# A change to a kernel

A Trainium2 kernel in raw Bass. Each change is traced through the code before it is run; then its result is given, and at the end why.

## The inputs

From the reference program:

~~~python
D_MODEL = 1024
BATCH = 1
SEQ = 2048
DEPTH = 2
DEC_BATCH = 8
DEC_SEQ = 1
PAST_LEN = 4096
PAGE_SIZE = 128
HEAD_DIM = 64
GROUP_W = D_MODEL // 4
CONV_W = GROUP_W
CONV_K = 3
RWKV_W = GROUP_W
RWKV_HEADS = RWKV_W // HEAD_DIM
LORA_W = 64
LORA_A = 64
RWKV_SHIFT_W = 3 * RWKV_W + LORA_W + LORA_A
MLA_HEADS = GROUP_W // HEAD_DIM
Q_RANK = 256
KV_RANK = 128
NOPE_DIM = 64
ROPE_DIM = 32
V_DIM = HEAD_DIM
MLA_W = MLA_HEADS * V_DIM
N_MEM = 256
MEM_HEADS = 4
MEM_W = MEM_HEADS * HEAD_DIM
D_MIX = CONV_W + RWKV_W + MLA_W + MEM_W
IN_SPLITS = (CONV_W, CONV_W, CONV_W, CONV_W, RWKV_SHIFT_W, RWKV_W, Q_RANK, KV_RANK, ROPE_DIM, MLA_W, MEM_W, MEM_W)
D_IN = 4 * CONV_W + RWKV_SHIFT_W + RWKV_W + Q_RANK + KV_RANK + ROPE_DIM + MLA_W + 2 * MEM_W
RWKV_SPLITS = (RWKV_W, RWKV_W, RWKV_W, LORA_W, LORA_A)
Q_BLOCK = 128
RMS_EPS = 1e-6
LNX_EPS = 64e-5
ROPE_BASE = 10000.0
DECAY_SCALE = 0.6065306597
MLA_SCALE = (NOPE_DIM + ROPE_DIM) ** -0.5
NEG_INF = -1e30
~~~

The reference program's inputs, by name, type and shape:

~~~text
x_prompt: float32 [1, 2048, 1024]
x_sample: float32 [8, 1, 1024]
cache_ckv: float32 [2, 320, 128, 128]
cache_krope: float32 [2, 320, 128, 32]
cache_mem_k: float32 [2, 8, 256, 4, 64]
cache_mem_v: float32 [2, 8, 256, 4, 64]
state_conv: float32 [2, 8, 2, 256]
state_rwkv_shift: float32 [2, 8, 896]
state_rwkv: float32 [2, 8, 4, 64, 64]
page_table: int32 [8, 32]
mem_prompt: float32 [1, 256, 1024]
pre_norm_g: float32 [2, 1024]
post_norm_g: float32 [2, 1024]
w_in: float32 [2, 1024, 3360]
w_out: float32 [2, 1024, 1024]
conv_w: float32 [2, 3, 256]
rwkv_mu: float32 [2, 896]
rwkv_w0: float32 [2, 256]
rwkv_w2: float32 [2, 64, 256]
rwkv_a0: float32 [2, 256]
rwkv_a2: float32 [2, 64, 256]
rwkv_k_k: float32 [2, 256]
rwkv_k_a: float32 [2, 256]
rwkv_r_k: float32 [2, 4, 64]
rwkv_lnx_g: float32 [2, 256]
rwkv_lnx_b: float32 [2, 256]
mla_q_norm_g: float32 [2, 256]
mla_w_uq: float32 [2, 256, 384]
mla_kv_norm_g: float32 [2, 128]
mla_w_uk: float32 [2, 128, 4, 64]
mla_w_uv: float32 [2, 128, 4, 64]
mem_norm_g: float32 [2, 1024]
w_mem_k: float32 [2, 1024, 256]
w_mem_v: float32 [2, 1024, 256]
~~~

## The kernel

This version passes the check below. Parts that the changes do not touch are left out, as marked.

~~~python
from contextlib import ExitStack
import concourse.bass as bass
import numpy as np
from concourse import mybir
F32 = mybir.dt.float32
BF16 = mybir.dt.bfloat16
I32 = mybir.dt.int32
ALU = mybir.AluOpType
ACT = mybir.ActivationFunctionType
AX = mybir.AxisListType.X
MULT, ADD, SUB, POW, MAX, MIN = ALU.mult, ALU.add, ALU.subtract, ALU.pow, ALU.max, ALU.min
P = 128
# ... lines 13 to 17 left out
T = 256
# ... lines 19 to 22 left out
NH = 4
PAST, PAGE, NPHYS = 4096, 128, 320
NPG = PAST // PAGE
R, RD, NOPE = 128, 32, 64
# ... lines 27 to 52 left out
CONSTS = [("ident", 128), ("bones", 128), ("ones", 128), ("mgram", 192), ("m1t", 64), ("mlev", 6 * 64),
# ... lines 54 to 62 left out
def constants():
# ... lines 64 to 73 left out
    lev = [(lr // (2 * w) == lq // (2 * w)) & (lr % (2 * w) >= w) & (lq % (2 * w) < w) for w in (1, 2, 4, 8, 16, 32)]
    put("m1t", ((lq // 2 == lr // 2) & (lq % 2 == 1) & (lr % 2 == 0)) * 1.0)
    put("mlev", np.concatenate(lev, 1) * 1.0)
    put("id64", (r % 64 == np.arange(64)[None, :]) * 1.0)
    put("scan", np.broadcast_to((np.arange(T) % C != 0)[None, :] * 1.0, (P, T)))
# ... lines 79 to 83 left out
def rope_tables():
    half = RD // 2
    inv = np.power(np.float32(10000.0), (-np.arange(half, dtype=np.float32) / np.float32(half)))
# ... lines 87 to 107 left out
    def at(self, it, k):
        return it * self.n + (k + self.base)
def build_program(nc, a):
    ctx = ExitStack()
    with ctx:
# ... lines 113 to 157 left out
        XX = sb("XX", [P, NH, 2, P])
# ... lines 159 to 174 left out
        PP = [ctx.enter_context(nc.psum_tensor(f"bank{i}", [P, 512], F32)) for i in range(8)]
# ... lines 176 to 181 left out
        An = [flat3(OO)[:, i * 256:(i + 1) * 256].rearrange("p (h t) -> p h t", h=NH) for i in (0, 1)]
        Om = [flat3(OO)[:, i * 256:(i + 1) * 256].rearrange("p (h t) -> p h t", h=NH) for i in (2, 3)]
# ... lines 184 to 189 left out
        Qs = [flat4(PT)[:, i * 256:(i + 1) * 256].rearrange("p (h t) -> p h t", h=NH) for i in range(2)]
        XI = [flat4(XX)[:, i * 512:(i + 1) * 512].rearrange("p (k h t) -> p k h t", k=2, h=NH) for i in range(2)]
# ... lines 192 to 240 left out
        mlev = K("mlev").rearrange("p (a q) -> p a q", a=6)
        def bc(ap, shape):
            return ap.broadcast_to(shape)
# ... lines 244 to 308 left out
        s_qrd = sig("inverse_first_read", 10)
        s_xx = sig("inverse_second_product", 10)
        s_xxr = sig("inverse_updated", 10)
# ... lines 312 to 402 left out
        def _(sp):
# ... lines 404 to 408 left out
            for l in range(L):
# ... lines 410 to 444 left out
                put(postg[:, :], a["post_norm_g"][sl, :].broadcast_to([P, D]))
# ... lines 446 to 557 left out
        def _(pe):
            def mm(out, lhsT, rhs, start=True, stop=True):
                return pe.matmul(out, lhsT, rhs, start=start, stop=stop, skip_group_check=True)
# ... lines 561 to 613 left out
            def rest(B, n):
                for s in range(B.steps, B.steps + n):
                    if s < 16:
                        tile(B, 17 + s // 8, s % 8, s % 8 + 1)
                    elif s < 24:
                        h, t = (s - 16) // 2, s % 2
                        if s % 4 == 0:
                            pe.wait_ge(s_qn.h, s_qn.at(B.it, 1))
                            pe.wait_ge(s_pa.h, s_pa.at(B.ip, 18 + h // 2))
                        q = mm(PP[6 + h // 2][:, (h % 2) * T:(h % 2 + 1) * T], wuq[:, t, h, :], qd[:, t, :], t == 0, t == 1)
                        if s % 4 == 3:
                            q.then_inc(s_qp.h, 1)
                    elif s < 28:
                        h = s - 24
                        if h == 0:
                            pe.wait_ge(s_qpr.h, s_qpr.at(B.it, 1))
                        q = mm(PP[6][64 * (h % 2):64 * (h % 2) + 64, (h // 2) * T:(h // 2 + 1) * T], wukn[:, h * NOPE:(h + 1) * NOPE], ckr[:, :])
                        if h == 3:
                            q.then_inc(s_ql.h, 1)
                    elif s < 32:
                        j = (s - 28) // 2
                        if s == 28:
                            pe.wait_ge(s_qpr.h, s_qpr.at(B.it, 2))
                            pe.wait_ge(s_krr.h, s_krr.at(B.it, 1))
                        if s % 2 == 0:
                            tr(PP[7][:, j * P:(j + 1) * P], ckr[:, j * P:(j + 1) * P], P)
                        else:
                            q = tr(PP[7][:, T + j * RD:T + (j + 1) * RD], krr[:, j * P:(j + 1) * P], RD)
                        if s == 31:
                            q.then_inc(s_kr.h, 1)
                    elif s < 34:
                        if s == 32:
                            pe.wait_ge(s_qla.h, s_qla.at(B.it, 1))
                        q = mm(PP[6][:, (s - 32) * T:(s - 31) * T], ckr[:, (s - 32) * P:(s - 31) * P], wuv[:, :])
                        if s == 33:
                            q.then_inc(s_kr.h, 1)
                    else:
                        tile(B, 19 + (s - 34) // 8, (s - 34) % 8, (s - 34) % 8 + 1)
                B.steps += n
# ... lines 653 to 666 left out
                                  pr[r0:r0 + 64, 6, 1:1 + B.n])
                last.then_inc(s_lo.h, 1)
            def key_norms(B):
                pe.wait_ge(s_sq.h, s_sq.at(B.it, 1))
                mm(halves(6, B.n), bones, T2[:, :, 0:B.n]).then_inc(s_sqd.h, 1)
            def latent_norms(B):
                pe.wait_ge(s_sq.h, s_sq.at(B.it, 2))
                mm(PP[7][:, 0:B.n], ones, sqn[:, 0, 0:B.n])
                mm(PP[7][:, T:T + B.n], ones, sqn[:, 1, 0:B.n], True, False)
                mm(PP[7][:, T:T + B.n], ones, sqn[:, 2, 0:B.n], False, True).then_inc(s_sqd.h, 1)
            def bonus(B):
                pe.wait_ge(s_sq.h, s_sq.at(B.it, 3))
                mm(halves(3 if B.prompt else 6, B.n), bones, T2[:, :, 0:B.n]).then_inc(s_sqd.h, 1)
            def queries(B):
                n = B.n
                pe.wait_ge(s_qn.h, s_qn.at(B.it, 1))
                pe.wait_ge(s_lor.h, s_lor.at(B.it, 1))
                for h in range(NH):
                    for t in range(2):
                        last = mm(PP[4 + h // 2][:, (h % 2) * T:(h % 2) * T + n], wuq[:, t, h, :],
                                  qd[:, t, 0:n], t == 0, t == 1)
                last.then_inc(s_qp.h, 2)
            def latent_queries(B):
                n = B.n
                pe.wait_ge(s_bor.h, s_bor.at(B.it, 1))
                pe.wait_ge(s_qpr.h, s_qpr.at(B.it, 2))
                pe.wait_ge(s_qlr.h, s_qlr.at(B.l, 1))
                for h in range(NH):
                    last = mm(PP[4 + h // 2][:, (h % 2) * T:(h % 2) * T + n], wukT[:, h, :], Q96[0:NOPE, h, 0:n])
                last.then_inc(s_ql.h, 1)
            def latents(B):
                w = min(B.n, P)
                pe.wait_ge(s_qla.h, s_qla.at(B.it, 1))
                pe.wait_ge(s_krr.h, s_krr.at(B.it, 1))
                for j in range(B.tiles):
                    tr(PP[5][0:w, j * P:j * P + P], ckr[:, j * P:j * P + w], P)
                    last = tr(PP[6][0:w, j * RD:(j + 1) * RD], krr[:, j * P:j * P + w], RD)
                last.then_inc(s_kr.h, 2)
            def rwkv_chunks(B):
                ip = B.ip
                pe.wait_ge(s_pa.h, s_pa.at(ip, 15))
                bonus(B)
                pe.wait_ge(s_rt.h, s_rt.at(B.it, 1))
                def natural(j):
                    if j:
                        pe.wait_ge(s_ntr.h, s_ntr.at(ip, 2))
                        pe.wait_ge(s_anr.h, s_anr.at(ip, 1))
                    for p in range(2):
                        for i, src in enumerate((pr[:, 4 + p, 1 + j * P:1 + (j + 1) * P], Kt[:, p, j * P:(j + 1) * P],
                                                 Bp[:, p, j * P:(j + 1) * P])):
                            tr(PP[4 + p][:, i * P:(i + 1) * P], src, P)
                    for p in range(2):
                        for c in range(2):
                            for h in range(2):
                                o = 3 * P + p * 64
                                last = mm(PP[4 + h][half(c), o:o + 64], KR[half(h), p, j, 0, half(c)], Bp[half(h), p, tok(j, c)])
# ... lines 723 to 728 stand in the diff
                    for p in range(2):
                        for col, src in ((0, Bp), (P, Kt)):
                            for c in range(2):
                                for h in range(2):
                                    last = mm(PP[2 * j + h][half(c), p * T + col:p * T + col + P], src[half(h), p, tok(j, c)],
                                              KR[half(h), p, j, :, half(c)])
                    last.then_inc(s_gr.h, 1)
                def first_product(lev, j):
                    pe.wait_ge(s_om.h, s_om.at(ip, lev * 2 + j + 1))
                    if lev == 0:
                        pe.wait_ge(s_gm.h, s_gm.at(ip, j + 1))
# ... lines 740 to 751 stand in the diff
                                for c in range(2):
                                    o = T + j * P + p * 64
                                    mm(PP[1 + 2 * h][half(c), o:o + 64], gram[j][half(c), 2 * p + h, 1, :],
                                       nats[j][half(c), p, 0, half(h)], j == 0 and p == 0, False)
                def second_product(lev, j):
# ... lines 757 to 770 stand in the diff
                rest(B, 4)
                pe.wait_ge(s_bor.h, s_bor.at(B.it, 1))
                grams(1)
                rest(B, 4)
                natural(1)
                rest(B, 12)
# ... lines 777 to 785 stand in the diff
                for j in range(2):
                    for c in range(2):
                        n = j * 2 + c
                        if n == 0:
                            pe.wait_ge(s_xxr.h, s_xxr.at(ip, 9))
                        else:
                            pe.wait_ge(s_sur.h, s_sur.at(ip, n))
                        for p in range(2):
                            for h in range(2):
                                o = T + j * P + p * 64
                                last = mm(PP[1 + 2 * h][half(c), o:o + 64], KR[half(h), p, j, 0, half(c)], BD[half(h), p, :], False, True)
                        last.then_inc(s_x0.h, 1)
                        if n == 1:
                            pe.wait_ge(s_xxr.h, s_xxr.at(ip, 10))
                        if j:
                            pe.wait_ge(s_yr.h, s_yr.at(ip, c + 1))
                        for p in range(2):
                            for h in range(2):
                                mm(PP[4 + c][half(h), p * 64:(p + 1) * 64], BD[half(h), p, :], KR[half(h), p, j, 1, half(c)], p == 0, False)
                        for p in range(2):
                            for h in range(2):
                                mm(PP[2][half(h), p * 64:(p + 1) * 64], nats[j][half(c), p, 1, half(h)], nats[j][half(c), p, 0, half(h)], p == 0, False)
                        rest(B, 2)
                        pe.wait_ge(s_x0r.h, s_x0r.at(ip, n + 1))
                        for p in range(2):
                            for h in range(2):
                                last = mm(PP[0][half(c), p * P + 64 * h:p * P + 64 * h + 64], XI[j][half(c), 0, 2 * p + h, :], X0[half(c), p, half(h)])
                        last.then_inc(s_sa.h, 1)
                        rest(B, 2)
                        pe.wait_ge(s_sar.h, s_sar.at(ip, n + 1))
                        for p in range(2):
                            for h in range(2):
                                last = mm(PP[2][half(h), p * 64:(p + 1) * 64], nats[j][half(c), p, 2, half(h)], SA[half(c), p, half(h)], False, True)
                        last.then_inc(s_su.h, 1)
                        for p in range(2):
                            for h in range(2):
                                o = PP[4 + c][half(h), p * 64:(p + 1) * 64]
                                mm(o, nats[j][half(c), p, 0, half(h)], gram[j][half(c), 2 * p + h, 2, :], False, False)
                                last = mm(o, SA[half(c), p, half(h)], gram[j][half(c), 2 * p + h, 0, :], False, True)
                        last.then_inc(s_y.h, 1)
                        rest(B, 2)
                rest(B, 82 - B.steps)
            def attention(B, l, m, e):
                n0, n = steps_before(l, m, e), 8 * (m + 1)
                def scores(c):
                    _, kc, p, j, h = chunk_of(c, m)
                    w = chunk_width(B, c, m)
                    mm(PP[score_bank(c)][:, 0:w], Q96[:, 2 * p + h, j * P:(j + 1) * P],
                       keysT[:, 2 * p + h, kc * KC:kc * KC + w]).then_inc(s_as.h, 1)
                def turn(c):
                    pe.wait_ge(s_ae.h, n0 + c + 1)
                    if c >= 2:
                        pe.wait_ge(s_ar[chunk_of(c - 2, m)[4]].h, n0 // 2 + copies_of(c - 2, m) + 1)
                    for i in range(chunk_width(B, c, m) // P):
                        last = tr(PP[2 + c % 2][:, i * P:(i + 1) * P], Sm[:, c % 2, i * P:(i + 1) * P], P)
                    last.then_inc(s_at.h, 1)
                def values(x):
                    c = (2 * (x // (m + 1)) + 1) * (m + 1) + x % (m + 1)
                    _, kc, p, j, _ = chunk_of(c, m)
                    pe.wait_ge(s_ar[0].h, n0 // 2 + x + 1)
                    pe.wait_ge(s_ar[1].h, n0 // 2 + x + 1)
                    even, odd = PTe[(2 * p + j) % 2][x % (m + 1)], PTo[x % 4]
                    k = chunk_width(B, c, m) // P
                    o = slice((2 * p + j) * P, (2 * p + j + 1) * P)
                    for i in range(k):
                        first, final = x % (m + 1) == 0 and i == 0, x % (m + 1) == m and i == k - 1
                        v = vals[:, kc * 4 + i, 2 * p * HD:(2 * p + 2) * HD]
                        mm(PP[4][0:HD, o], v[:, 0:HD], even[:, i // 2, i % 2, :], first, final)
                        last = mm(PP[4][HD:P, o], v[:, HD:P], odd[:, i, :], first, final)
                    last.then_inc(s_av.h, 1)
                pe.wait_ge(s_kvd.h, s_kvd.at(B.it, 1))
                pe.wait_ge(s_krt.h, s_krt.at(B.ip, 2))
                pe.wait_ge(s_pa.h, s_pa.at(B.ip, NTILES - 2))
                pe.wait_ge(s_yr.h, s_yr.at(B.ip, 4))
                for c in range(5):
                    scores(c)
                for c in range(n):
                    turn(c)
# ... lines 864 to 886 left out
            def memory_scores(B, j):
                J = slice(j * P, (j + 1) * P)
                for h in range(2):
                    q = slice(64 * h, 64 * h + 64)
# ... lines 891 to 975 left out
            def decode(n, slot):
# ... lines 977 to 989 left out
                def rotary(half):
                    if half == 0:
# ... lines 992 to 995 left out
                    for i in range(4):
                        last = tr(PP[6][:, i * P:(i + 1) * P], krg[:, (4 * half + i) * P:(4 * half + i + 1) * P], P)
                    last.then_inc(s_dt.h, 1)
                def scores(half):
                    pe.wait_ge(s_dtr.h, s_dtr.at(n, 10 if half else 5))
                    out = [PP[7][32 * j:32 * j + 32, half * P:(half + 1) * P] for j in range(4)]
# ... lines 1002 to 1004 left out
                    for j in range(4):
                        last = mm(out[j], QRz[:, b, :], krT[half][:, j * P:(j + 1) * P], False, True)
# ... lines 1007 to 1041 left out
                elif slot == 7:
                    pe.wait_ge(s_dsr.h, s_dsr.at(n, 1))
                    for half in range(2):
                        last = tr(PP[6][:, half * P:(half + 1) * P], dS[:, half * P:(half + 1) * P], P)
# ... lines 1046 to 1112 left out
        def _(v):
            def drain():
                v.drain()
            def scalars(ap, n):
                return ap.unsqueeze(2).broadcast_to([ap.shape[0], ap.shape[1], n])
# ... lines 1118 to 1140 left out
            def shift(B, a0, a1, seen):
# ... lines 1142 to 1145 left out
                if B.prompt:
                    v.tensor_copy(halo[:, a0:a1], pr[:, a0:a1, n:n + 1].rearrange("p a o -> p (a o)"))
                    v.tensor_tensor(d, pr[:, a0:a1, 0:n], cur, SUB)
                else:
                    v.tensor_copy(raw[:, a0:a1, :], cur)
                    v.tensor_tensor(d, shs[:, a0:a1, 0:n], cur, SUB)
# ... lines 1152 to 1159 left out
            def rwkv_prepare(B):
# ... lines 1161 to 1181 left out
                if B.prompt:
# ... lines 1183 to 1185 left out
                    last = v.tensor_tensor(T3[:, :, :], Ls[:, :, :], sw[:, :, :], SUB)
# ... lines 1187 to 1268 left out
            def rotary(B, part):
                cos, sin = (cs[NOPE:NOPE + RD, i:i + 1, :].broadcast_to([RD, NH, T]) for i in range(2))
# ... lines 1271 to 1277 left out
                v.tensor_scalar(keysT[NOPE:NOPE + RD, :, bass.ds(B.tok, T)], krr[:, :].unsqueeze(1).broadcast_to([RD, NH, T]), 1.0, None, MULT)\
                    .then_inc(s_kvd.h, 1)
            def convolution(B, part):
                if part < 2:
                    convolve(T, [[u[:, p, 0:T], u[:, p, 1:1 + T]] for p in range(2)], (part,))
                    return
                v.tensor_copy(u[:, :, 0:2], u[:, :, T:T + 2])
                seen_tiles(B, 19)
                v.tensor_tensor(mix[:, 0:2, :], mix[:, 0:2, :], T3[:, :, :], MULT)
                v.wait_ge(s_ge.h, s_ge.at(B.ip, 1))
                v.scalar_tensor_tensor(sw[:, :, :], sw[:, :, :], 1.0, aa[:, :, :], ADD, MULT)
                drain()
                v.scalar_tensor_tensor(mix[:, 0:2, :], mix[:, 0:2, :], 0.5, sw[:, :, :], MULT, MULT)
            def gate(B, i, g):
                x = mix[:, 2 + 2 * i:4 + 2 * i, :]
                v.wait_ge(s_ge.h, s_ge.at(B.ip, i + 2))
                v.scalar_tensor_tensor(x, g[:, :, :], 1.0, x, ADD, MULT)
            def rotate_queries(B):
                n = B.n
                cos, sin = (cs[0:RD, i:i + 1, 0:n].broadcast_to([RD, NH, n]) for i in range(2))
                v.wait_ge(s_qp.h, s_qp.at(B.it, 2))
                tmp, qs = OT[0:RD, :, 0:n], qr[0:RD, :, 0:n]
                for i in range(2):
                    H = slice(2 * i, 2 * i + 2)
                    q = [PP[4 + i][a0:a0 + RD, :].rearrange("p (a t) -> p a t", a=2)[:, :, 0:n] for a0 in (NOPE, NOPE + RD)]
                    v.tensor_tensor(qs[:, H, :], q[0], cos[:, H, :], MULT)
                    v.tensor_tensor(tmp[:, H, :], q[1], sin[:, H, :], MULT)
                drain()
                v.tensor_tensor(qr2[:, :, :], qs, tmp, ADD).then_inc(s_qlr.h, 1)
            def rotate_keys(B):
                n = B.n
                v.wait_ge(s_cs.h, s_cs.at(B.it, 32))
                v.tensor_tensor(krp[:, 0:n], krp[:, 0:n], cs[0:RD, 1, 0:n], MULT)
                v.tensor_tensor(krr[:, 0:n], krr[:, 0:n], cs[0:RD, 0, 0:n], MULT)
                drain()
                v.tensor_tensor(krr[:, 0:n], krr[:, 0:n], krp[:, 0:n], ADD).then_inc(s_krr.h, 1)
            def store_latents(B):
                v.wait_ge(s_kr.h, s_kr.at(B.it, 1))
                v.tensor_copy(st[:, 47:48], st[:, 46:47]).then_inc(s_kvd.h, 1)
                drain()
            def rwkv_chunks(B):
                ip = B.ip
                def level_block(lev, j):
                    if lev:
                        v.wait_ge(s_q.h, s_q.at(ip, (lev - 1) * 2 + j + 1))
                    v.tensor_tensor(Om[j], An[j], mlev[:, lev + 1:lev + 2, :].broadcast_to([P, NH, 64]), MULT).then_inc(s_om.h, 1)
                for j in range(2):
                    v.wait_ge(s_gr.h, s_gr.at(ip, j + 1))
                    for h in range(2):
                        g4 = PP[2 * j + h][:, :].rearrange("p (a k t) -> p a k t", a=2, k=4)
                        v.tensor_tensor(XI[j][:, 0, h:h + 3:2, :], g4[:, :, 0, :], K("m1t").unsqueeze(1).broadcast_to([P, 2, 64]), MULT)
                        last = v.tensor_tensor(gram[j][:, h:h + 3:2, :, :], g4[:, :, 1:4, :],
                                               mgram.unsqueeze(1).broadcast_to([P, 2, 3, 64]), MULT)
                    last.then_inc(s_gm.h, 1)
                    if j == 0:
                        bonus(B)
                    v.wait_ge(s_ntr.h, s_ntr.at(ip, 2 * j + 2))
                    for h in range(2):
# ... lines 1336 to 1342 stand in the diff
                    level_block(0, j)
                    if j == 0:
                        convolution_input(B)
                        latents(B)
                for lev in range(5):
                    if lev < 4:
                        for j in range(2):
                            level_block(lev + 1, j)
                    if lev < 2:
                        convolution(B, lev)
                    elif lev < 4:
# ... lines 1354 to 1362 stand in the diff
                        Q = slice(64 * c, 64 * c + 64)
                        n = j * 2 + c
                        t = j * P + c * 64 + 63
                        v.tensor_tensor(Sd[:, :, :], BD[:, :, :], eP[:, :, t:t + 1].broadcast_to([P, 2, HD]), MULT)
                        v.wait_ge(s_x0.h, s_x0.at(ip, n + 1))
                        for h in range(2):
                            o = T + j * P
                            last = v.tensor_copy(X0[Q, :, 64 * h:64 * h + 64], PP[1 + 2 * h][Q, o:o + P].rearrange("p (a t) -> p a t", a=2))
                        last.then_inc(s_x0r.h, 1)
                        if n == 1:
                            convolution(B, 2)
                        elif n == 3:
                            gate(B, 0, Ls)
                        v.wait_ge(s_sa.h, s_sa.at(ip, n + 1))
                        v.tensor_scalar(SA[Q, :, :], PP[0][Q, 0:T].rearrange("p (a t) -> p a t", a=2), -1.0, None, MULT).then_inc(s_sar.h, 1)
                        drain()
                        v.wait_ge(s_su.h, s_su.at(ip, n + 1))
                        for p in range(2):
                            last = v.scalar_tensor_tensor(BD[:, p, :], PP[2][:, p * HD:(p + 1) * HD], eP[:, p, t:t + 1], Sd[:, p, :], MULT, ADD)
                        last.then_inc(s_sur.h, 1)
                        drain()
            def centre(B):
                n = B.n
                y = yy[:, :, 0:n]
                v.wait_ge(s_lm.h, s_lm.at(B.it, 1))
                v.scalar_tensor_tensor(y, halves(2, n), -1.0 / HD, y, MULT, ADD)
                drain()
                if B.prompt:
                    v.wait_ge(s_av.h, pairs_done(B) + s_av.base)
                v.tensor_tensor(T2[:, :, 0:n], y, y, MULT).then_inc(s_lc.h, 1)
            def variance(B):
                n = B.n
                v.wait_ge(s_lv.h, s_lv.at(B.it, 1))
                v.tensor_scalar(T1[:, :, 0:n], halves(2, n), 1.0 / HD, LN_EPS, MULT, ADD).then_inc(s_rw.h, 1)
            def rwkv_finish(B):
                n = B.n
                y, t = yy[:, :, 0:n], T1[:, :, 0:n]
                v.wait_ge(s_rd.h, s_rd.at(B.it, 2))
                v.reciprocal(t, t)
                drain()
                v.tensor_tensor(y, y, t, MULT)
                drain()
                for p in range(2):
                    v.tensor_scalar(yy[:, p, 0:n], yy[:, p, 0:n], V("lg", p), V("lb", p), MULT, ADD)
                drain()
                v.tensor_tensor(y, y, bon[:, :, 0:n], ADD)
                drain()
                v.scalar_tensor_tensor(mx(B)[:, 2:4, 0:n], mx(B)[:, 2:4, 0:n], 0.5, y, MULT, MULT).then_inc(s_lvr.h, 1)
            def attention(B, l, m, e):
                n0, n = steps_before(l, m, e), 8 * (m + 1)
                def masked_max(c):
                    row, kc, _, _, _ = chunk_of(c, m)
                    w, bank = chunk_width(B, c, m), PP[score_bank(c)]
                    v.wait_ge(s_as.h, n0 + c + 1)
                    if kc == m:
                        v.tensor_tensor(bank[:, w - P:w], bank[:, w - P:w], fmask[:, :], ADD)
# ... lines 1419 to 1466 left out
            def residual(B):
# ... lines 1468 to 1470 left out
                for j in range(B.tiles):
# ... lines 1472 to 1477 left out
                    for i in range(2):
                        q = slice(i * 512, (i + 1) * 512)
# ... lines 1480 to 1487 left out
            def spread(vec3, sig_out, l, i):
# ... lines 1489 to 1491 left out
                for a_ in range(2):
                    last = v.tensor_tensor(e4[:, :, a_, :], vec3[:, a_, :].unsqueeze(2).broadcast_to([P, NS, 64]),
                                           K("id64").unsqueeze(1).broadcast_to([P, NS, 64]), MULT)
                last.then_inc(sig_out.h, 1)
            def sample_rwkv(l):
# ... lines 1497 to 1501 left out
                for i in range(5):
# ... lines 1503 to 1505 left out
                    for q in range(2):
# ... lines 1507 to 1516 left out
                        elif i == 2:
                            v.tensor_tensor(w_, rows, scalars(sab[:, 8 * q:8 * q + 8], 64), MULT)
                            drain()
                            v.tensor_tensor(SD[:, 8 * q:8 * q + 8, :], SD[:, 8 * q:8 * q + 8, :], w_, SUB)
                        elif i == 3:
                            for b in range(4):
                                vb = pr[:, 4:6, 1 + 4 * q + b:2 + 4 * q + b].broadcast_to([P, 2, 64])
# ... lines 1524 to 1536 left out
            def sample_queries(l):
# ... lines 1538 to 1540 left out
                v.tensor_tensor(f(T1f[:, 0:32]), ql[:, :, 0:n], ckr[:, 0:n].unsqueeze(1).broadcast_to([P, NH, n]), MULT)
                v.tensor_tensor(f(T3f[0:RD, 0:32]), qr2[:, :, 0:n], krr[:, 0:n].unsqueeze(1).broadcast_to([RD, NH, n]), MULT)\
# ... lines 1543 to 1549 left out
            def decode_operands(n):
                b = n % NS
                v.tensor_copy(QLd, ql[:, :, b].unsqueeze(1).broadcast_to([P, 4, NH]))
                v.tensor_tensor(X0[:, :, :], smq[:, :, b:b + 1].broadcast_to([P, 2, P]), ident.unsqueeze(1).broadcast_to([P, 2, P]), MULT)\
                    .then_inc(s_qe.h, 1)
            def decode_memory_scores(n):
                v.wait_ge(s_dml.h, s_dml.at(n, 32))
                v.wait_ge(s_qbr.h, s_qbr.at(n, 1))
                v.tensor_tensor(dmt, dmk[:, :, :], flat3(SA).unsqueeze(1).broadcast_to([P, 2, 256]), MULT)
# ... lines 1559 to 1569 left out
            def decode_shift(n):
# ... lines 1571 to 1577 left out
                v.tensor_tensor(sd[:, 32:36], sns[:, b, :], PP[7][:, 400:404], SUB)
                v.tensor_tensor(sd[:, 40:48].rearrange("p (t h) -> p t h", t=2), sd[:, 64:72].rearrange("p (t h) -> p t h", t=2),
                                PP[7][:, 404:408].unsqueeze(1).broadcast_to([P, 2, NH]), SUB).then_inc(s_dm2.h, 1)
            def decode_finish(n):
# ... lines 1582 to 1584 left out
                v.tensor_tensor(fin[:, 4:8], sd[:, 48:52], sck[:, b:b + 1].broadcast_to([P, NH]), MULT)
# ... lines 1586 to 1594 left out
            def sample_memory(l):
                v.reciprocal(msum[:, :, :, :].rearrange("p b a h -> p (b a h)"), msum[:, :, :, :].rearrange("p b a h -> p (b a h)"))
                drain()
                for h in range(2):
                    H = slice(64 * h, 64 * h + 64)
# ... lines 1600 to 1701 left out
        def _(act):
# ... lines 1703 to 1709 left out
            for l in range(L):
# ... lines 1711 to 1739 left out
                def tile_cols(j):
                    return slice(j * P, (j + 1) * P)
                def take_tile(B, t, o):
# ... lines 1743 to 1745 left out
                    if B.ns:
                        act.activation(sproj[0:f, t, :], PP[bank][0:f, T:T + NS], ACT.Copy)
                    if f == 64:
                        act.activation(krp[:, :], PP[bank][RD:2 * RD, 0:T], ACT.Copy)
                    act.activation(o, PP[bank][0:o.shape[0], 0:T], ACT.Copy).then_inc(s_pa.h, 1)
                def begin(B):
# ... lines 1752 to 1754 left out
                    def take(name):
                        for t, (g, i, c, f) in enumerate(TILES):
# ... lines 1757 to 1768 left out
                            else:
                                if f == 64:
                                    act.activation(krp[:, 0:n], sproj[RD:2 * RD, t, :], ACT.Copy)
                                act.activation(o, sproj[0:o.shape[0], t, :], ACT.Copy).then_inc(s_pas.h, 1)
# ... lines 1773 to 1798 left out
                    else:
                        last = act.activation(eN[:, :, 0:n], Ls[:, :, 0:n], ACT.Copy)
# ... lines 1801 to 1809 left out
                    for i in range(2):
                        last = act.activation(Q96[0:NOPE, 2 * i:2 * i + 2, 0:n], halves(4 + i, n, NOPE), ACT.Copy)
                    last.then_inc(s_qpr.h, 2)
                    act.wait_ge(s_ql.h, s_ql.at(it, 1))
                    for i in range(2):
                        last = act.activation(ql[:, 2 * i:2 * i + 2, :], halves(4 + i, n), ACT.Copy)
# ... lines 1816 to 1819 left out
                    act.activation(cko[0:n, :], PP[5][0:n, 0:P], ACT.Copy)
                    act.activation(kro[0:n, 0, :], PP[6][0:n, 0:RD], ACT.Copy).then_inc(s_coe.h, 1)
# ... lines 1822 to 1824 left out
                def decode(n, t):
                    def keys(g, order):
                        act.wait_ge(s_dt.h, s_dt.at(n, order))
                        act.activation(kTs[g % 4], PP[4 + g % 2][:, :], ACT.Copy).then_inc(s_dtr.h, 1)
                    def rotary(half, order):
                        act.wait_ge(s_dt.h, s_dt.at(n, order))
                        act.activation(krT[half], PP[6][:, :], ACT.Copy).then_inc(s_dtr.h, 1)
# ... lines 1832 to 1837 left out
                    elif t == 3:
                        rotary(0, 5)
                        act.wait_ge(s_qb.h, s_qb.at(n, 1))
                        act.activation(flat3(SA), PP[7][:, 0:256], ACT.Copy).then_inc(s_qbr.h, 1)
                    elif t == 5:
                        act.wait_ge(s_ds.h, s_ds.at(n, 1))
                        keys(4, 6)
                        keys(5, 7)
                        rotary(1, 8)
                        keys(6, 9)
                        keys(7, 10)
                    elif t == 6:
                        act.wait_ge(s_ds.h, s_ds.at(n, 2))
                        act.activation(dS, PP[7][:, 0:2 * P], ACT.Copy).then_inc(s_dsr.h, 1)
                    elif t == 9:
                        act.wait_ge(s_dm2.h, s_dm2.at(n, 1))
                        sc = PP[6][:, 0:2 * P].rearrange("p (g x) -> p g x", x=32)
                        pb = Pb.rearrange("p (g c h) -> p g c h", g=8, h=NH)
                        for h in range(NH):
                            act.activation(pb[:, :, :, h], sc[:, :, h:16:NH], ACT.Exp, bias=sd[:, 28 + h:29 + h], scale=MLA_SCALE,
                                           accum_out=sd[:, 52 + h:53 + h])
                        act.activation(sd[:, 48:52], sd[:, 32:36], ACT.Exp, scale=MLA_SCALE)
                        act.activation(sd[:, 56:64], sd[:, 40:48], ACT.Exp, scale=MEM_SCALE).then_inc(s_dxe.h, 1)
                    elif t == 10:
                        act.wait_ge(s_dv.h, s_dv.at(n, 1))
                        for j in range(4):
                            last = act.activation(dav4[32 * j:32 * j + NH, :], PP[7][32 * j:32 * j + NH, 256:384], ACT.Copy)
                        last.then_inc(s_dvc.h, 1)
                def finish(B):
                    it, w = B.ot, min(B.n, P)
                    act.wait_ge(s_wou.h, s_wou.at(it, KD))
                    for j in range(B.tiles):
                        for i in range(2):
                            last = act.activation(junk[0:w, (2 * j + i) * 512:(2 * j + i + 1) * 512], PP[4 + 2 * j + i][0:w, :], ACT.Square,
                                                  accum_out=st[0:w, 8 + 2 * j + i:9 + 2 * j + i])
                    last.then_inc(s_os.h, 1)
                    if not B.prompt:
                        act.wait_ge(s_of.h, s_of.at(it, 1))
                        act.dma_start(xres[sn, S:S + NS, :].rearrange("a p d -> p (a d)"), xin[0:NS, 0, :]).then_inc(s_od.h, 16)
                def variance_root(B):
                    act.wait_ge(s_rw.h, s_rw.at(B.it, 2))
                    act.activation(T1[:, :, 0:B.n], T1[:, :, 0:B.n], ACT.Sqrt).then_inc(s_rd.h, 1)
                def block(B, m, e):
                    ip = B.ip
                    begin(B)
                    take_tile(B, 15, u[:, 0, 2:2 + T])
                    take_tile(B, 16, u[:, 1, 2:2 + T])
                    def natural(j):
                        act.wait_ge(s_nt.h, s_nt.at(ip, j + 1))
                        for p in range(2):
                            act.activation(nats[j][:, p, :, :], PP[4 + p][:, 0:3 * P].rearrange("p (a t) -> p a t", t=P), ACT.Copy).then_inc(s_ntr.h, 1)
                    def queries(i):
                        act.wait_ge(s_qp.h, s_qp.at(B.it, i + 1))
                        H = slice(2 * i, 2 * i + 2)
                        x = PP[6 + i][:, :].rearrange("p (a t) -> p a t", a=2)
                        act.activation(Q96[0:NOPE, H, :], x[0:NOPE], ACT.Copy)
                        act.activation(qr[NOPE:NOPE + RD, H, :], x[NOPE:NOPE + RD], ACT.Copy)
                        act.activation(Q96[NOPE:NOPE + RD, H, :], x[NOPE + RD:P], ACT.Copy).then_inc(s_qpr.h, 1)
                    def level(lev):
                        for j in range(2):
# ... lines 1898 to 1904 stand in the diff
                            act.wait_ge(s_cv.h, s_cv.at(ip, 1))
                        act.activation(yy[:, :, n * 64:(n + 1) * 64], PP[4 + n % 2][:, 0:P].rearrange("p (a t) -> p a t", a=2), ACT.Copy).then_inc(s_yr.h, 1)
                    def gate(x, g):
                        act.drain()
                        act.activation(g[:, :, :], x, ACT.Tanh, scale=0.5).then_inc(s_ge.h, 1)
                    natural(0)
                    take_tile(B, 17, mix[:, 0, :])
                    natural(1)
                    take_tile(B, 18, mix[:, 1, :])
                    if B.block == 1:
                        act.wait_ge(s_sts.h, s_sts.at(l, s_sts.n))
                    queries(0)
                    level(0)
                    queries(1)
                    level(1)
                    act.wait_ge(s_ql.h, s_ql.at(B.it, 1))
                    for h in range(2):
                        last = act.activation(keysT[0:NOPE, h:h + 3:2, bass.ds(B.tok, T)],
                                              PP[6][64 * h:64 * h + 64, :].rearrange("p (a t) -> p a t", a=2), ACT.Copy)
                    last.then_inc(s_qla.h, 1)
                    act.wait_ge(s_kr.h, s_kr.at(B.it, 1))
                    act.wait_ge(s_co.h, s_co.at(B.it, 0))
                    act.activation(ckvN, PP[7][:, 0:T].rearrange("p (a t) -> p a t", a=2), ACT.Copy)
                    act.activation(kro[:, :, :], PP[7][:, T:T + 2 * RD].rearrange("p (a t) -> p a t", a=2), ACT.Copy).then_inc(s_krt.h, 1)
                    act.wait_ge(s_krt.h, s_krt.at(ip, 1))
                    for out, src in ((a["ckv"], ckvN), (a["krope"], kro[:, :, :])):
                        act.dma_start(out[sl, bass.ds(B.tok, T), :].rearrange("a (t p) c -> p (a t) c", p=P), src).then_inc(s_co.h, 16)
                    level(2)
                    act.wait_ge(s_kr.h, s_kr.at(B.it, 2))
                    act.activation(vals[:, bass.ds(B.block * 2, 2), :], PP[6][:, :].rearrange("p (a t) -> p a t", a=2), ACT.Copy).then_inc(s_krt.h, 1)
                    level(3)
                    take_tile(B, 19, aa[:, 0, :])
                    level(4)
                    take_tile(B, 20, aa[:, 1, :])
                    gate(aa[:, :, :], sw)
                    if B.turns:
                        sum_squares(B.px + 1)
                    rwkv_out(0)
                    take_tile(B, 21, mix[:, 2, :])
                    rwkv_out(1)
                    take_tile(B, 22, mix[:, 3, :])
                    gate(mix[:, 2:4, :], Ls)
                    rwkv_out(2)
                    if B.turns:
                        act.wait_ge(s_sur.h, s_sur.at(ip, 2))
                        normalise(B.px + 1, 0)
                    rwkv_out(3)
                    take_tile(B, 23, mix[:, 4, :])
                    take_tile(B, 24, mix[:, 5, :])
                    gate(mix[:, 4:6, :], Kt)
                    n0 = steps_before(l, m, e)
                    def probs(c):
                        row, kc, _, _, _ = chunk_of(c, m)
                        w = chunk_width(B, c, m)
                        act.wait_ge(s_an.h, s_an.at(ip, row + 1))
                        if c >= 2:
# ... lines 1961 to 1963 left out
                    def take(c):
# ... lines 1965 to 1967 left out
                        if h:
                            if x >= 4:
                                act.wait_ge(s_av.h, n0 // 2 + x - 3 + s_av.base)
                            act.activation(PTo[x % 4][:, 0:k, :], PP[2 + c % 2][:, 0:k * P].rearrange("p (a t) -> p a t", a=k), ACT.Copy)\
# ... lines 1972 to 1976 left out
                        if k == 1:
                            last = act.activation(o[:, 0, 0, :], PP[2 + c % 2][:, 0:P], ACT.Copy)
                        elif k == 3:
                            act.activation(o[:, 0, :, :], q[:, 0:2, :], ACT.Copy)
                            last = act.activation(o[:, 1, 0, :], q[:, 2, :], ACT.Copy)
                        else:
                            last = act.activation(o[:, 0:k // 2, :, :], q.rearrange("p (a b) t -> p a b t", b=2), ACT.Copy)
# ... lines 1984 to 1997 left out
                    for j in range(2):
                        act.wait_ge(s_mt.h, s_mt.at(ip, j + 1))
                        for q in range(2):
                            last = act.activation(PTm[j][:, q, :, :], PP[6 * j + q][:, :].rearrange("p (a t) -> p a t", a=4), ACT.Copy)
# ... lines 2002 to 2036 left out
                take_h(px, 0, slice(T, T + NS), 2)
# ... lines 2038 to 2046 left out
        def _(pool):
# ... lines 2048 to 2059 left out
            def root(want, done, it, n, ap, k=1):
                pool.wait_ge(want.h, want.at(it, n))
                half = mhalf[0:ap.shape[0], :]
                if len(ap.shape) == 3:
                    half = half.unsqueeze(2)
                pool.tensor_tensor(ap, ap, half.broadcast_to(list(ap.shape)), POW).then_inc(done.h, k)
# ... lines 2066 to 2140 left out
~~~

## The check

Each version is built for the chip and then run in the instruction-level simulator with its race detector on. The run must end, and the outputs must be finite and agree with the reference within bounds. A version can fail by a data race, a semaphore race, a deadlock, NaN or inf, wrong values, a read of memory that it has not written, or a refusal by the build. The simulator fills memory that was never written with NaN and refuses most reads of bytes that still belong to an earlier tile.

## Change 1, to the kernel above

~~~diff
--- before.py
+++ after.py
@@ -723,6 +723,8 @@
                     last.then_inc(s_nt.h, 1)
                 def half(i):
                     return slice(64 * i, 64 * i + 64)
+                def crossed(q, c):
+                    return 1 - c if q >= 2 else c
                 def tok(j, c):
                     return slice(j * P + 64 * c, j * P + 64 * c + 64)
                 def grams(j):
@@ -740,12 +742,14 @@
                         pe.wait_ge(s_grr.h, s_grr.at(ip, j + 1))
                     else:
                         pe.wait_ge(s_xxr.h, s_xxr.at(ip, (lev - 1) * 2 + j + 1))
-                    for q in range(NH):
+                    for q in (0, 2, 1, 3):
                         for c in range(2):
-                            last = mm(PP[2 * j][half(c), q * 64:(q + 1) * 64], Om[j][half(c), q, :], XI[j][half(c), 0, q, :])
+                            o = PP[2 * j + q // 2][half(crossed(q, c)), (q % 2) * 64:(q % 2 + 1) * 64]
+                            last = mm(o, Om[j][half(c), q, :], XI[j][half(c), 0, q, :])
                     last.then_inc(s_q.h, 1)
                 def values_of_chunks():
                     pe.wait_ge(s_ntr.h, s_ntr.at(ip, 4))
+                    pe.wait_ge(s_qrd.h, s_qrd.at(ip, 10))
                     for j in range(2):
                         for p in range(2):
                             for h in range(2):
@@ -757,14 +761,17 @@
                     pe.wait_ge(s_qrd.h, s_qrd.at(ip, lev * 2 + j + 1))
                     if lev == 0:
                         pe.wait_ge(s_anr.h, s_anr.at(ip, j + 1))
-                    for q in range(NH):
-                        for c in range(2):
-                            o = PP[4 + j][half(c), q * P:(q + 1) * P]
-                            last = mm(o[:, 0:64], XI[j][half(c), 1, q, :], Qs[j][half(c), q, :])
+                    for pair in ((0, 2), (1, 3)):
+                        for q in pair:
+                            for c in range(2):
+                                x, t = half(crossed(q, c)), (q % 2) * 64
+                                o = PP[2 * j + 1][half(c), T + t:T + t + 64] if q >= 2 else PP[4 + j][half(c), t:t + 64]
+                                last = mm(o, XI[j][x, 1, q, :], Qs[j][x, q, :])
                         if lev < 4:
-                            for c in range(2):
-                                o = PP[4 + j][half(c), q * P:(q + 1) * P]
-                                last = mm(o[:, 64:P], Qs[j][half(c), q, :], XI[j][half(c), 1, q, :])
+                            for q in pair:
+                                for c in range(2):
+                                    x = half(crossed(q, c))
+                                    last = mm(PP[4 + j][x, T + q * 64:T + (q + 1) * 64], Qs[j][x, q, :], XI[j][x, 1, q, :])
                     last.then_inc(s_xx.h, 1)
                 natural(0)
                 grams(0)
@@ -777,9 +784,9 @@
                 for lev in range(5):
                     first_product(lev, 0)
                     first_product(lev, 1)
-                    if lev == 0:
+                    rest(B, 3)
+                    if lev == 4:
                         values_of_chunks()
-                    rest(B, 3)
                     second_product(lev, 0)
                     second_product(lev, 1)
                     rest(B, 3)
@@ -1336,7 +1343,10 @@
                         last = v.tensor_copy(An[j][:, h:h + 3:2, :], PP[4 + h][:, 3 * P:4 * P].rearrange("p (a t) -> p a t", a=2))
                     last.then_inc(s_anr.h, 1)
                     drain()
-                    v.tensor_tensor(XI[j][:, 1, :, :], An[j], mlev[:, 0:1, :].broadcast_to([P, NH, 64]), MULT)
+                    v.tensor_tensor(XI[j][:, 1, 0:2, :], An[j][:, 0:2, :], mlev[:, 0:1, :].broadcast_to([P, 2, 64]), MULT)
+                    for c in range(2):
+                        Q, X = slice(64 * c, 64 * c + 64), slice(64 - 64 * c, 128 - 64 * c)
+                        v.tensor_tensor(XI[j][X, 1, 2:4, :], An[j][Q, 2:4, :], mlev[Q, 0:1, :].broadcast_to([64, 2, 64]), MULT)
                     drain()
                     xi = XI[j].rearrange("p k h t -> p (k h) t")
                     v.tensor_tensor(xi, K("id64").unsqueeze(1).broadcast_to([P, 2 * NH, 64]), xi, SUB).then_inc(s_grr.h, 1)
@@ -1354,9 +1364,12 @@
                         rotary(B, lev - 2)
                     for j in range(2):
                         v.wait_ge(s_xx.h, s_xx.at(ip, lev * 2 + j + 1))
-                        k = 2 if lev < 4 else 1
-                        d = PP[4 + j][:, :].rearrange("p (h k t) -> p k h t", h=NH, k=2)[:, 0:k, :, :]
-                        v.tensor_tensor(XI[j][:, 0:k, :, :], XI[j][:, 0:k, :, :], d, SUB).then_inc(s_xxr.h, 1)
+                        d = PP[4 + j][:, :].rearrange("p (h t) -> p h t", t=64)
+                        if lev < 4:
+                            v.tensor_tensor(XI[j][:, 1, :, :], XI[j][:, 1, :, :], d[:, 4:8, :], SUB)
+                        v.tensor_tensor(XI[j][:, 0, 0:2, :], XI[j][:, 0, 0:2, :], d[:, 0:2, :], SUB)
+                        d = PP[2 * j + 1][:, T:T + P].rearrange("p (h t) -> p h t", t=64)
+                        v.tensor_tensor(XI[j][:, 0, 2:4, :], XI[j][:, 0, 2:4, :], d, SUB).then_inc(s_xxr.h, 1)
                     drain()
                 for j in range(2):
                     for c in range(2):
@@ -1898,7 +1911,8 @@
                             act.wait_ge(s_q.h, s_q.at(ip, lev * 2 + j + 1))
                             if lev:
                                 act.wait_ge(s_xx.h, s_xx.at(ip, (lev - 1) * 2 + j + 1))
-                            act.activation(Qs[j], PP[2 * j][:, 0:T].rearrange("p (a t) -> p a t", t=64), ACT.Copy).then_inc(s_qrd.h, 1)
+                            act.activation(Qs[j][:, 0:2, :], PP[2 * j][:, 0:P].rearrange("p (a t) -> p a t", t=64), ACT.Copy)
+                            act.activation(Qs[j][:, 2:4, :], PP[2 * j + 1][:, 0:P].rearrange("p (a t) -> p a t", t=64), ACT.Copy).then_inc(s_qrd.h, 1)
                     def rwkv_out(n):
                         act.wait_ge(s_y.h, s_y.at(ip, n + 1))
                         if n == 0:
~~~

### Trace

1. The hunks, in order.
   - PE helper `crossed(q, c)`: swaps the 64-partition half for q = 2, 3.
   - PE `first_product`: order (0, 2, 1, 3), output now in bank 2j + q//2, columns (q%2)*64, half crossed. `values_of_chunks` gains a wait for `s_qrd` 10.
   - PE `second_product`: the update of XI part 0 goes to bank 4+j columns 0:128 (q < 2) and bank 2j+1 columns 256:384 (q >= 2). The update of part 1 goes to bank 4+j columns 256:512.
   - PE level loop: `values_of_chunks` moves from lev 0 to lev 4, after `rest(B, 3)` and before the second products.
   - DVE seed of `XI[j][:, 1]`: heads 2, 3 are written to the opposite half.
   - DVE level update: split into three subtractions (two at lev 4), `s_xxr` on the last.
   - ACT `level`: Qs copied from banks 2j and 2j+1, `s_qrd` on the second copy.

2. Layout of the first product. For q = 2, c = 0 the operands `Om[j][half(0), 2]` and `XI[j][half(0), 0, 2]` share partitions 0:64, and the output is in partitions 64:128 of bank 2j+1, columns 0:64. q = 3 takes columns 64:128. ACT copies `PP[2 * j + 1][:, 0:P]` into `Qs[j][:, 2:4]`, so Qs for heads 2, 3 is crossed. Heads 0, 1 stay straight in bank 2j columns 0:128. The copy covers exactly what was written.

3. Layout of the second product. q = 2, c = 0: x = 64:128, and `XI[j][x, 1, 2]` must be chunk 0 there. The seed for c = 0 has Q = 0:64 and X = 64:128, writing `XI[j][X, 1, 2:4]` from `An[j][Q, 2:4]`; both inputs start at partition 0. Then `id64` minus xi covers all partitions, and id64 is built with r % 64, so it is the same in both halves. The product lands in `half(c)`, straight, as part 0 needs. The part 1 update uses x for operands and output, so it stays crossed. d[:, 4:8] is columns 256:512, matching T + q*64 for q = 0..3. The arithmetic of levels 0 to 3 closes.

4. Row tiles inside the levels: can two row tiles write one bank and quadrant? Bank 2j+1 half c always gets row half 1-c in both products; banks 2j and 4+j half c always get row half c. The Trainium skill's PSUM page warns of different row tiles into the same bank and quadrant, and these products alone do not do that.

5. Bank reuse between levels. `first_product(1, 0)` writes bank 1 columns 0:128 after `s_xxr` 1, and the DVE read of bank 1 columns 256:384 carries that increment. `second_product(lev, j)` writes bank 2j+1 after `s_qrd` lev*2+j+1, which is on the later ACT copy, in bank 2j+1. At lev 0 bank 1 still holds grams, but `first_product` waits `s_gm` 1, and for j = 1 `s_gm` 2, so the grams have been read. Middle trip lev 2, j = 1: wait `s_xxr` 4, from lev 1, j = 1. This closes.

6. Deadlock from the new wait? `s_qrd` 10 comes from ACT `level(4)`. Before it ACT does `take_tile(B, 19, ...)`. The steps before the levels are 4 + 4 + 12 = 20, and each level adds 6; level 3 covers steps 38 to 43, and tile 19 is steps 34 to 41, issued before level 4. ACT `level(4)` also needs `s_q` 9 and 10, from first products issued ahead of `values_of_chunks`, and `s_xx` 7 and 8 from level 3. No cycle appears in the printed lines.

7. Does the moved `values_of_chunks` keep its result? It writes `PP[1 + 2 * h]` at `T + j * P + p * 64`, so banks 1 and 3, columns 256:512, with start at j = 0, p = 0 and no stop. Next in program order is `second_product(4, 0)`, whose `PP[2 * j + 1][half(c), T + t:T + t + 64]` is bank 1 columns 256:384 with start True. `second_product(4, 1)` does the same in bank 3. The chunk values of j = 0 are overwritten before anything reads them. By the PSUM page, a first matmul also clears the written-bits of the whole bank in its quadrants, so columns 384:512 lose theirs.

8. Consequence. The later `mm(..., KR..., BD..., False, True)` adds at columns 256:384 onto the level 4 second product rather than onto the values, and at 384:512 it overwrites instead of accumulating. X0 feeds SA, BD and yy, so the outputs would be finite and wrong on every schedule. The mismatch itself is seen only when outputs are compared.

9. Is the DVE read of the new area ordered against the next PE write? At lev 4, j = 1 DVE runs
   `v.wait_ge(s_xx.h, ... 10)`, then the part 0 subtraction for heads 0, 1 from bank 5, then reads `PP[3][:, 256:384]` and increments `s_xxr` to 10.
   PE after `second_product(4, 1)` runs steps 47 to 49, the tail of tile 20 (steps 42 to 49), then for n = 0:
   `pe.wait_ge(s_xxr.h, s_xxr.at(ip, 9))`
   and writes `PP[1 + 2 * h][half(0), 256 + p*64 ...]`. With h = 1 that is bank 3, partitions 0:64, columns 256:320 and 320:384.
   `s_xxr` 9 follows only the j = 0 update. The wait for 10 stands under `if n == 1`. PE is thus free to write bank 3 while DVE has yet to read it.

10. Could another wait order them? The body of `tile` is left out, but steps 47 to 49 are pieces 5, 6 and 7 of a tile already begun. BD and KR are ready before, and the n = 0 branch has only the wait for 9. No printed line waits for `s_xxr` 10 before those matmuls. Previously the j = 1 read was in bank 5, and PE's n = 0 chunk products wrote banks 1, 3, 4, 2 and 0, so 9 was enough; with the read in bank 3 it is not.

11. Timing of the two. When DVE posts 9 it still has a bank 5 subtraction to finish before the bank 3 read, while PE needs only two short matmuls to bank 1 and bank 3. The accesses are close together and may well meet in either order. The PSUM page makes a TensorE write beside a VectorE read of one bank and quadrant a collision.

12. Remaining places. n = 1 first waits for `s_sur` 1, which DVE posts after that read, and is safe. A further point: `values_of_chunks` writes bank 1 half c from row half c, and `second_product(4, 0)` writes it from row half 1-c with only `s_qrd` 9 between, a value already passed. That is a second possible bank conflict between row tiles.

13. Weighing. Two faults stand: the overwritten chunk values, certain but visible only at the final comparison, and the unordered PE write of bank 3 columns 256:384 against the DVE read at level 4, j = 1. The second lies in the first prompt block and is met while the run is under way, so the race detector is expected to stop the run with a data race before values are compared. If it did not, wrong values would follow.

Verdict before the run: it fails with a data race (chance of passing: 3 in 100).

### Result

The version failed with a data race.

~~~text
PsumBankConflict: PSUM bank conflict (core 0): PE WRITE(bank1) and the earlier PE WRITE(bank1) both use PSUM bank 1, partitions 0-31, and nothing orders them: the earlier instruction is PE instruction #547 and engine PE is only synchronized with PE instructions through #531. PSUM collision: two Tensor Engine matmuls from different row tiles (stationary operands at SBUF partitions 0 and 64, tiling mode 64x64) write the same PSUM bank quadrant (partitions 0-63 and 0-63) without ordering. The PE array runs different row tiles of one tiling mode concurrently; on trn2 this is NRT error 1004 (PSUM_COLLISION) at 4 or more fp32 columns per matmul and silently wrong sums at 1-2 columns.
Prior Instruction I-1767 :  PE Matmult out=[dt.float32@bank1_set+448:[[512, 64], [1, 64]]] in=[dt.float32@T12_set+384:[[1024, 64], [1, 64]], dt.float32@G_set+1216:[[2048, 64], [1, 64]]] start_tensor_calc=False stop_tensor_calc=False tile_size=(64, 64) tile_position=(0, 0) 
Current Instruction I-1774 :  PE Matmult out=[dt.float32@bank1_set+256:[[512, 64], [1, 64]]] in=[dt.float32@PT_set+65664:[[1024, 64], [1, 64]], dt.float32@XX_set+65920:[[1024, 64], [1, 64]]] start_tensor_calc=True stop_tensor_calc=True tile_size=(64, 64) tile_position=(64, 0) 
~~~

## Trying a fix

Step 12 found it: bank1+448, row 0, is `values_of_chunks` (j = 1, p = 1); bank1+256, row 64, is `second_product(4, 0)`, q = 2. Heads 2, 3 need bank 2j, whose use `s_qrd` orders; bank 2 then requires `s_xxr` 10 at n = 0.

~~~diff
--- before.py
+++ after.py
@@ -766,5 +766,5 @@
                             for c in range(2):
                                 x, t = half(crossed(q, c)), (q % 2) * 64
-                                o = PP[2 * j + 1][half(c), T + t:T + t + 64] if q >= 2 else PP[4 + j][half(c), t:t + 64]
+                                o = PP[2 * j][half(c), T + t:T + t + 64] if q >= 2 else PP[4 + j][half(c), t:t + 64]
                                 last = mm(o, XI[j][x, 1, q, :], Qs[j][x, q, :])
                         if lev < 4:
@@ -795,5 +795,5 @@
                         n = j * 2 + c
                         if n == 0:
-                            pe.wait_ge(s_xxr.h, s_xxr.at(ip, 9))
+                            pe.wait_ge(s_xxr.h, s_xxr.at(ip, 10))
                         else:
                             pe.wait_ge(s_sur.h, s_sur.at(ip, n))
@@ -1369,5 +1369,5 @@
                             v.tensor_tensor(XI[j][:, 1, :, :], XI[j][:, 1, :, :], d[:, 4:8, :], SUB)
                         v.tensor_tensor(XI[j][:, 0, 0:2, :], XI[j][:, 0, 0:2, :], d[:, 0:2, :], SUB)
-                        d = PP[2 * j + 1][:, T:T + P].rearrange("p (h t) -> p h t", t=64)
+                        d = PP[2 * j][:, T:T + P].rearrange("p (h t) -> p h t", t=64)
                         v.tensor_tensor(XI[j][:, 0, 2:4, :], XI[j][:, 0, 2:4, :], d, SUB).then_inc(s_xxr.h, 1)
                     drain()
~~~

Banks 1 and 3 now keep the chunk values and their written-bits until the KR products, so the overwrite of step 7 ends too. In banks 0 and 2, `s_qrd` precedes each second product and `s_xxr` each next first product. The wait for 10 covers bank 2 at n = 0 and makes no cycle, since `second_product(4, 1)` is already issued. The remaining risk is a left-out user of these banks. Chance of passing: 88 in 100.

The patched version passed the check.

The run confirms that the three hunks together leave no conflict, deadlock or wrong value for this check; it tested none alone, and the patched version was not run on a chip.

The patch cures the fault, and heads 2, 3 keep a bank apart from heads 0, 1 in the first product and in the update of part 0; the update of part 1 has all four heads in bank 4+j. The wait for 10 at n = 0 also holds products in banks 1, 3 and 4, for which 9 is enough. A wait for 10 directly before the `PP[2]` products would do; the n = 1 wait is now redundant.

## Why change 1 failed

The message and the PSUM skill page give the rule: different row tiles of one tiling mode may not write one bank and quadrant at once. Before the change the level products kept to banks 0, 2, 4 and 5, each from the row half that it wrote, so banks 1 and 3 held only the values after the grams.

A chip can meet this fault, since nothing orders the two writes: these are 64-column matmuls, and the page gives error 1004 from 4 fp32 columns when such writes collide.

The trace in hindsight. The trace's verdict was right, but it rested on another pair as first: DVE's read of bank 3. Step 12 named the real one, as "a second possible bank conflict between row tiles".

Step 13 is false in that "Two faults stand" leaves out the pair of step 12, and it expects the stop at "the unordered PE write of bank 3"; the run stopped at bank 1, PE against PE, earlier in program order.

Step 11's "PE needs only two short matmuls" leaves out `rest(B, 3)`, which also stands before them, and `second_product(4, 1)` may still be running when DVE posts 9.

Step 10 leans on the left-out body of `tile`.

The bank 3 pair was likely a race (not run). The overwriting in step 7 follows from the code (not run). Step 8 is false for columns 256:320: the q = 3 product, issued after q = 2 with start True, clears the written-bits of those columns, so the later `KR` by `BD` matmul overwrites there and adds onto the second product only at 320:384. The values would be wrong either way. The patched version has neither.

To carry over. When matmuls are moved next to others or given crossed partition halves, list for each bank and quadrant the stationary operand's start partition of consecutive PE writes in one tiling mode. Where it changes, look for a wait that covers the earlier write and has not already been met before it.
